# A change to a kernel

A Trainium2 kernel in raw Bass. Each change is traced through the code before it is run; then its result is given, and at the end why.

## The inputs

From the reference program:

~~~python
D_MODEL = 2048
BATCH = 1
SEQ = 256
DEPTH = 2
MEM_TOKENS = 256
EPS = 1e-6
ROPE_THETA = 10000.0
Q_BLOCK = 128
MLA_HEADS = D_MODEL // 256
QK_NOPE_DIM = 128
QK_ROPE_DIM = 64
QK_HEAD_DIM = QK_NOPE_DIM + QK_ROPE_DIM
V_HEAD_DIM = 128
Q_LORA_RANK = D_MODEL // 4
KV_LORA_RANK = D_MODEL // 8
MLA_WIDTH = MLA_HEADS * V_HEAD_DIM
CONV_WIDTH = D_MODEL // 4
CONV_K = 3
MEM_HEADS = 4
MEM_HEAD_DIM = D_MODEL // 16
MEM_WIDTH = MEM_HEADS * MEM_HEAD_DIM
MIX_WIDTH = MLA_WIDTH + CONV_WIDTH + MEM_WIDTH
IN_SPLITS = (Q_LORA_RANK, KV_LORA_RANK, QK_ROPE_DIM, CONV_WIDTH, CONV_WIDTH, CONV_WIDTH, MEM_WIDTH, MIX_WIDTH)
IN_COLS = Q_LORA_RANK + KV_LORA_RANK + QK_ROPE_DIM + 3 * CONV_WIDTH + MEM_WIDTH + MIX_WIDTH
DEPTH_2 = 1
GRID_W = 64
CTX_LEN = 256
N_MIXERS = 3
N_MOD = 6
MLP_HIDDEN = 4 * D_MODEL
NORM_EPS = 1e-6
FNET_GROUPS = 8
FNET_GROUP_DIM = D_MODEL // FNET_GROUPS
HGRN_EXPAND = 128
HGRN_HEADS = D_MODEL // HGRN_EXPAND
HGRN_DK = HGRN_EXPAND
HGRN_CHUNK = 16
def setup_inputs(seed=0):
    out = dict(first_inputs(seed))
    for name, value in second_inputs(seed + 1).items():
        if name != "x":
            out[name + "_2"] = value
    return out
def setup_inputs(seed=0):
    import zlib
    import numpy as np
    out = dict(_drawn_inputs(seed))
    spreads = {}
    factors = {'q_norm_g': 8.0, 'kv_norm_g': 8.0, 'mem_norm_g': 8.0, 'b_mod_2': 6.4, 'norm_g_2': 4.31}
    for name, (base, spread) in spreads.items():
        noise = np.random.default_rng([zlib.crc32(name.encode()), seed]).standard_normal(out[name].shape)
        drawn = base * np.exp(spread * noise) if base else spread * noise
        out[name] = __import__('jax').numpy.asarray(drawn.astype(out[name].dtype))
    for name, factor in factors.items():
        out[name] = (out[name] * factor).astype(out[name].dtype)
    return out
~~~

## The kernel

This version passes the check below. Parts that the changes do not touch are left out, as marked.

~~~python
from contextlib import ExitStack
import concourse.bass as bass
from concourse import mybir
F32 = mybir.dt.float32
F32R = mybir.dt.float32r
I32 = mybir.dt.int32
BF16 = mybir.dt.bfloat16
ALU = mybir.AluOpType
ACT = mybir.ActivationFunctionType
AX_X = mybir.AxisListType.X
P = 128
D = 2048
SEQ = 256
MT = SEQ // P
KT = D // P
DEPTH = 2
HEADS, NOPE, ROPE, VD = 8, 128, 64, 128
# ... lines 18 to 33 left out
UNITW = 2048
RAW = 4
HIR = 4
AHEAD = 3
GROUPS = (
# ... lines 39 to 45 left out
UNIT_AT = [sum(g[3] for g in GROUPS[:i]) for i in range(NG + 1)]
LU = UNIT_AT[-1]
LH = 2 * LU
H_AT = [2 * u for u in UNIT_AT]
G_OF = {name: i for i, name in reversed(list(enumerate(g[0] for g in GROUPS)))}
# ... lines 51 to 65 left out
def dve_reads(l, g):
    return l * len(DVE_READS) + sum(r <= g for r in DVE_READS)
# ... lines 68 to 73 left out
def stage_end(step):
    return min(s + 8 for s in BY_TOKEN if step < s + 8)
# ... lines 76 to 91 stand in the diff
MOD_UNITS = 192
# ... lines 93 to 103 stand in the diff
        if s % 8:
            yield FN_H + s
# ... lines 106 to 119 left out
def mod_plan():
    units, sums, free = {}, {}, -1
    for step in mod_slots():
# ... lines 123 to 125 left out
        if len(units) in MOD_LAST:
# ... lines 127 to 129 left out
            sums[free] = MOD_LAST.index(len(units))
    return units, sums
# ... lines 132 to 140 stand in the diff
TURN_PARTS = (6.28125, 0.001934051513671875, 1.255422830581665e-06, 2.430840251310684e-10)
def half_of(step):
# ... lines 143 to 146 left out
def build_program(nc, x, memt, positions, small, w_in, w_uq, w_ukv, w_mk, w_mv, w_o, post_g,
# ... lines 148 to 150 left out
    with ctx:
        origin = nc.sbuf_base + (-nc.sbuf_base) % 64
        def at(name, shape, kb, dt=F32):
            return nc.alloc_sbuf_tensor_at(name, shape, dt, offset=origin + int(kb * 1024))
        def sem(name):
            return ctx.enter_context(nc.semaphore(name))
# ... lines 157 to 159 left out
        raw = [at(f"raw{i}", [P, UNITW], 64 + 8 * i) for i in range(RAW)]
        wlo = [at(f"wlo{i}", [P, UNITW], 64 + 8 * i, F32R) for i in range(RAW)]
        whi = [at(f"whi{i}", [P, UNITW // 2], 96 + 4 * i, F32R) for i in range(HIR)]
        X = at("X", [P, MT, D], 112)
        A = 128
# ... lines 165 to 178 left out
        otok = at("otok", [P, MT, D], A + 12)
# ... lines 180 to 198 left out
        memx = at("memx", [P, KT, SEQ], 48)
        msq = at("msq", [P, KT, SEQ], 32)
        memh = at("memh", [P, 8, SEQ], A + 28, F32R)
        meml = at("meml", [P, 8, SEQ], A + 36, F32R)
# ... lines 203 to 206 left out
        rowb = at("rowb", [P, D], A + 52)
        cross = at("cross", [P, CT, SEQ], A + 4)
        xhalf = [at(f"xhalf{i}", [P, 2, SEQ], 60 + 2 * i) for i in range(2)]
        pre = at("pre", [P, CT, SEQ], A + 28)
# ... lines 211 to 216 stand in the diff
        early = [at(f"early{i}", [P, 4, 1024], kb, F32R) for i, kb in enumerate((0, 32, 0))]
        m = A + 77
        ident = at("ident", [P, P], m)
# ... lines 220 to 226 stand in the diff
        A1 = at("A1", [P, KT], m + 1.5625)
        S1 = at("S1", [P, KT], m + 1.625)
# ... lines 229 to 231 left out
        sc = at("sc", [P, 96], m + 1.96875)
# ... lines 233 to 235 left out
        OM, OR = 46, 48
# ... lines 237 to 240 left out
        banks = ctx.enter_context(nc.psum_tensor("banks", [P, 8, 512], F32))
        flat_banks = banks.rearrange("p b n -> p (b n)")
        acc = [flat_banks[:, 1024 * i:1024 * (i + 1)] for i in range(2)]
        M = [banks[:, 4 + i, :] for i in range(4)]
        pair = [flat_banks[:, 1024 * i:1024 * (i + 1)] for i in range(4)]
        MODCOL = 480
# ... lines 247 to 256 stand in the diff
        ones_set, pow_set = sem("ones_set"), sem("pow_set")
        rope_step, ang_ready, sin_ready, c_exp, cv_step = map(sem, ("rope_step", "ang_ready", "sin_ready", "c_exp", "cv_step"))
        sq_step, pool_step = sem("sq_step"), sem("pool_step")
        mem_sq, mem_add, mem_sum, mem_ss, mem_rstd, mem_rot, mem_T, mem_row, mem_hi, mem_lo = map(sem, (
            "mem_sq", "mem_add", "mem_sum", "mem_ss", "mem_rstd", "mem_rot", "mem_T", "mem_row", "mem_hi", "mem_lo"))
        x_ss, x_rstd, x_xn, x_T, x_hi, x_lo = map(sem, ("x_ss", "x_rstd", "x_xn", "x_T", "x_hi", "x_lo"))
# ... lines 263 to 265 left out
        kpe_T, swap_in, rope_prod, rope_out, conv_step = map(sem, ("kpe_T", "swap_in", "rope_prod", "rope_out", "conv_step"))
# ... lines 267 to 271 left out
        mod_used, mod_T, mod_out = map(sem, ("mod_used", "mod_T", "mod_out"))
        r_ready, r_T, rows_ready, rows_out = map(sem, ("r_ready", "r_T", "rows_ready", "rows_out"))
        row_in = [sem(f"row_in{i}") for i in range(2)]
        token_done, row_out, x_part = map(sem, ("token_done", "row_out", "x_part"))
        csx_ready, ab_ps, ab_out, ab_val, f_ps, f_pq, f_mix, f_hi, f_lo = map(sem, (
            "csx_ready", "ab_ps", "ab_out", "ab_val", "f_ps", "f_pq", "f_mix", "f_hi", "f_lo"))
# ... lines 278 to 284 stand in the diff
            return ap.rearrange("p h n -> p (h n)")
        def load_unit(sp, u, dst, src):
            if u >= RAW:
                sp.wait_ge(half_used, 2 * (u - RAW) + 2)
# ... lines 289 to 295 stand in the diff
            return raw[u % RAW][:, 0:nk * n].rearrange("p (k n) -> p k n", k=nk)
        def hi_part(step, n):
            for i, s in enumerate(BY_TOKEN):
# ... lines 299 to 301 left out
        def split_hi(act, step):
            u, n = step // 2, half_of(step)
            arrived, n_in = loaded(step)
            act.wait_ge(arrived, n_in)
            if step >= HIR:
                act.wait_ge(half_used, free_after(step))
            nc.scalar.activation(hi_part(step, n), raw[u % RAW][:, (step % 2) * n:(step % 2) * n + n],
                                 ACT.Copy).then_inc(hi_ready, 1)
        def split_lo(dve, step):
            u, n = step // 2, half_of(step)
            dve.wait_ge(hi_ready, step + 1)
            part = slice((step % 2) * n, (step % 2) * n + n)
            nc.vector.tensor_tensor(wlo[u % RAW][:, part], raw[u % RAW][:, part],
                                    hi_part(step, n).bitcast(F32), ALU.subtract).then_inc(lo_ready, 1)
        def mm(o, a, b, start, stop):
            return nc.tensor.matmul(o, a, b, start=start, stop=stop, skip_group_check=True)
        def halves(step, width, nk):
            n = nk * width
            hi = hi_part(step, n).rearrange("p (k n) -> p k n", n=width)
            lo = wlo[step // 2 % RAW][:, (step % 2) * n:(step % 2) * n + n].rearrange("p (k n) -> p k n", n=width)
            return hi, lo
        def fm_half(step, ps, act_in, cols, k0, nk, first, last, width, only=None):
            hi, lo = halves(step, width, nk)
            ah, al = act_in
            for kk in only or range(nk):
                k = k0 + kk
                for t, col in enumerate(cols):
                    o = ps[:, t * SEQ:(t + 1) * SEQ]
                    mm(o, col(hi[:, kk, :]), ah[:, k, :], first and kk == 0 and t % 2 == 0, False)
                    mm(o, col(hi[:, kk, :]), al[:, k, :], False, False)
                    w = mm(o, col(lo[:, kk, :]), ah[:, k, :], False, last and kk == nk - 1)
            return w
        def tm_half(step, ps, act_in, k0, nk, first, last, width, tokens=range(MT)):
            hi, lo = halves(step, width, nk)
# ... lines 336 to 347 left out
        def fp_half(step, ps, k0, nk, first, last):
            hi, lo = halves(step, 256, nk)
# ... lines 350 to 356 left out
        def pair_half(step, b0, k0, nk, first, last):
            hi, lo = halves(step, 512, nk)
# ... lines 359 to 365 left out
        def ukv_half(step, ps, k, first, last):
            hi, lo = halves(step, 512, 1)
# ... lines 368 to 381 left out
        four = [lambda w, t=t: w[:, t * P:(t + 1) * P] for t in range(4)]
# ... lines 383 to 390 left out
        def _(sp):
            mem_w = (w_mk, w_mv)
            def load_mods(step):
                for s in (step, step + 1):
                    if s in MOD_AT:
                        j = MOD_AT[s]
                        if j >= MRING:
                            sp.wait_ge(mod_used, j - MRING + 1)
                        col, groups, j0 = MOD_PASS[pass_of(j)]
                        n, k = P // groups, (j - j0) * (P // groups)
                        sp.dma_start(modw[j % MRING][:, :], w_mod[k:k + n, col:col + 1024 * groups].rearrange(
                            "n (e c) -> n e c", e=groups)).then_inc(mod_in[j % MRING], 16)
            def load_mem(b):
# ... lines 404 to 413 stand in the diff
                       "gate": (w_in[l], C_GATE), "wo": (w_o[l], 0)}
                for g, (name, kind, width, units, nk) in enumerate(GROUPS):
                    for i in range(units):
# ... lines 417 to 423 stand in the diff
                            if l == 0 and i == 3:
                                sp.dma_start(ident[:, :], consts).then_inc(ident_in, 16)
                                sp.dma_start(cv[:, 0:KT], cvec).then_inc(c_in, 16)
                                sp.dma_start(ropev[:, :], rope_c).then_inc(rope_in, 16)
# ... lines 428 to 435 stand in the diff
                                load_mem(b)
                        else:
                            w, c0 = src[name]
                            if name == "gate":
                                of = g - G_OF[name]
# ... lines 441 to 465 left out
            for q in range(4):
                for n in range(8):
                    for i in range(4):
                        u = ML_H // 2 + 32 * q + 4 * n + i
# ... lines 470 to 480 stand in the diff
            nc.gpsimd.memset(sc[:, POW:POW + 2], -0.5).then_inc(pow_set, 1)
            nc.gpsimd.memset(sc[:, EPSC:EPSC + 2], EPS).then_inc(pow_set, 1)
            nc.gpsimd.memset(sc[:, PS:PS + 16], EPS).then_inc(pow_set, 1)
            nc.gpsimd.memset(sc[:, XP:XP + 8], EPS).then_inc(pow_set, 1)
# ... lines 485 to 512 left out
        def _(act):
# ... lines 514 to 524 left out
            def x_squares(stage, t):
                for c in range(2):
                    act.wait_ge(x_new, 2 + 4 * stage + 2 * t + c + 1)
                    nc.scalar.activation(junk[:, 1024 * c:1024 * (c + 1)], X[:, t, 1024 * c:1024 * (c + 1)], ACT.Square, scale=D ** -0.5,
                                         accum_out=sc[:, XP + XN * t + c:XP + XN * t + c + 1]).then_inc(x_part, 1)
                act.wait_ge(x_part, 4 * stage + 2 * t + 2)
            def token_end(stage, t):
                if t == 0:
                    act.wait_ge(token_done, stage + 1)
                else:
# ... lines 535 to 541 stand in the diff
                    act.wait_ge(half_used, l * LH + 4 * (f // 4 - 2) + 3 + f % 4 // 2)
                nc.scalar.activation(memh[:, f % 8, :], mem_tile(l, f), ACT.Copy,
                                     scale=gs[:, KT + f:KT + f + 1]).then_inc(mem_hi, 1)
            act.dma_start(gs[:, :], small[0]).then_inc(small_in, 16)
            act.wait_ge(ones_set, 1)
# ... lines 547 to 560 stand in the diff
                act.dma_start(scratch[i * KT:(i + 1) * KT, :], rows[i][:, :]).then_inc(rows_out, 16)
            def spread_row(i):
                part = scratch[i * KT:(i + 1) * KT, :]
                act.wait_ge(rows_out, 16 * i + 16)
                act.dma_start(rowb[:, :], part.rearrange("k p -> (k p)").partition_broadcast(P)).then_inc(row_in[i], 16)
            def rotary_hi(l, i):
                act.wait_ge(rope_out, l * 5 + i + 1)
                if i == 0:
                    nc.scalar.activation(krh[:, :], kr[:, :], ACT.Copy).then_inc(rope_hi, 1)
                else:
                    nc.scalar.activation(qr[0:64, 2 * i - 2, :], qpe[0:64, i - 1, :], ACT.Copy)
                    nc.scalar.activation(qr[64:128, 2 * i - 1, :], qpe[64:128, i - 1, :], ACT.Copy).then_inc(rope_hi, 1)
            def ended(act, l, g):
# ... lines 574 to 587 left out
                if g in PAIRED:
# ... lines 589 to 591 left out
                        act.wait_ge(conv_out, 2 * l + i + 1)
# ... lines 593 to 611 stand in the diff
                    act.sem_inc(acc_act, 1)
            def latent_normed(l, w):
                act.wait_ge(lat[w]["rstd"], l + 1)
                a = acc[acc_of(G_OF["qlat"] + w)]
# ... lines 616 to 625 left out
            def latent_hi(l, w, nt):
                hi = (qlh, kvh)[w]
                for k in range(nt):
# ... lines 629 to 631 left out
                    nc.scalar.activation(hi[:, k, :], latent_tile(w, k), ACT.Copy, scale=gs[:, 2 * KT + r:2 * KT + r + 1]).then_inc(lat[w]["hi"], 1)
            for l in range(DEPTH):
                base = l * LH
                for s in range(LH):
                    if base + s + AHEAD < stage_end(base + s):
# ... lines 637 to 650 stand in the diff
                        if s == MEM_AT[f]:
                            round_mem(l, f)
                    if l == 0 and s in MSQ_AT:
                        b = MSQ_AT.index(s)
                        four_tiles = slice(4 * b, 4 * b + 4)
                        act.wait_ge(mem_in[b], 16)
                        nc.scalar.activation(flat(msq[:, four_tiles, :]), flat(memx[:, four_tiles, :]), ACT.Square).then_inc(mem_sq, 1)
                    if l == 0 and s == MROW_AT + 1:
# ... lines 659 to 667 stand in the diff
                            if t == MT - 1:
# ... lines 669 to 787 left out
            def whole_squares(j):
                act.wait_ge(acc_dve, DVE1 + 12 + j + 1)
                row_squares([otok[:, t, j * 512:(j + 1) * 512] for t in range(MT)], j)
            for q in range(4):
                base = ML_H + 64 * q
                for s in range(64):
# ... lines 794 to 800 left out
                    if s in (8, 16, 24, 32):
                        j = s // 8 - 1
                        act.wait_ge(half_used, base + s)
                        nc.scalar.activation(cross[:, :, :], banks[:, 4 * (j % 2):4 * (j % 2) + 4, SEQ:], ACT.Copy).then_inc(m_cross, 1)
                        act.wait_ge(m_sq, 4 * q + j + 1)
                        nc.scalar.activation(Yhi[:, 4 * j:4 * j + 4, :], sqr[:, :, :], ACT.Copy).then_inc(m_hi, 1)
                    if q == 2 and s == 40:
                        act.wait_ge(r_T, 2)
                        nc.scalar.activation(rows[1][:, :], M[3][0:KT, 0:P], ACT.Copy).then_inc(rows_ready, 1)
# ... lines 810 to 817 stand in the diff
        @block.vector
        def _(dve):
            def tt(o, a, b, op):
                return nc.vector.tensor_tensor(o, a, b, op)
# ... lines 822 to 835 left out
            def mem_rest(l, f):
                dve.wait_ge(mem_hi, l * KT + f + 1)
                nc.vector.scalar_tensor_tensor(meml[:, f % 8, :], mem_tile(l, f), gs[:, KT + f:KT + f + 1],
                                               memh[:, f % 8, :].bitcast(F32), ALU.mult, ALU.subtract).then_inc(mem_lo, 1)
# ... lines 840 to 864 left out
            def mod_unit(at_step):
                j = MOD_AT[at_step]
                c = pass_of(j)
                _, groups, j0 = MOD_PASS[c]
# ... lines 869 to 881 left out
            def mod_added(at_step):
                if at_step - 1 in MOD_SUM:
                    c = MOD_SUM[at_step - 1]
                    col, groups, _ = MOD_PASS[c]
                    dve.wait_ge(mod_T, c + 1)
                    cols = modT[:, col // P:col // P + 8 * groups].rearrange("p (e t) -> p e t", e=groups)
                    tt(cols, M[3][:, MODCOL:MODCOL + 8 * groups].rearrange("p (t e) -> p e t", e=groups), cols, ALU.add).then_inc(mod_out, 1)
# ... lines 889 to 903 stand in the diff
                scaled_rows(acc[acc_of(G_OF["wo"] + i)], post, i, 2 * (4 * l + i)).then_inc(acc_dve, 1)
            def gate_ended(l, i, part_of):
                g = G_OF["gate"] + i
                two = gate[:, i % 2 * 2:i % 2 * 2 + 2, :]
                part = GATE_PART[i // 2]
                own = slice(4 * part, 4 * part + 4)
                n = l * 4 + i // 2 + 1
                if part_of == 0:
                    if i >= 2:
                        dve.wait_ge(y_lo, l * 4 + i // 2)
                    tt(two, halves_of(g), xhalf[acc_of(g)][:, :, :], ALU.add).then_inc(acc_dve, 1)
                if part_of == 1:
                    dve.wait_ge(g_tanh, 8 * l + i + 1)
                    nc.vector.scalar_tensor_tensor(two, xhalf[acc_of(g)][:, :, :], 1.0, two, ALU.add, ALU.mult).then_inc(x_sum, 1)
                if part_of == 2 and i % 2:
                    dve.wait_ge(x_sum, 8 * l + i + 1)
                    dve.wait_ge(o_out, l * NH + sum(q + PV_LAG <= H_AT[g + 1] for q in QK_AT))
                    nc.vector.scalar_tensor_tensor(flat(gate[:, :, :]), flat(gate[:, :, :]), 0.5, flat(O[:, own, :]),
                                                   ALU.mult, ALU.mult).then_inc(y_val, 1)
                if part_of == 3 and i % 2:
                    dve.wait_ge(y_hi, n)
                    tt(Ylo[:, own, :], gate[:, :, :], Yhi[:, own, :].bitcast(F32), ALU.subtract).then_inc(y_lo, 1)
            def halves_of(g):
                return acc[acc_of(g)].rearrange("p (t e n) -> p t e n", t=2, e=2)[:, :, 0, :]
            def rotary_lo(l, i):
                dve.wait_ge(rope_hi, l * 5 + i + 1)
                if i == 0:
                    w = tt(krl[:, :], kr[:, :], krh[:, :].bitcast(F32), ALU.subtract)
                else:
                    tt(qr[64:128, 2 * i - 2, :], qpe[0:64, i - 1, :], qr[0:64, 2 * i - 2, :].bitcast(F32), ALU.subtract)
                    w = tt(qr[0:64, 2 * i - 1, :], qpe[64:128, i - 1, :], qr[64:128, 2 * i - 1, :].bitcast(F32), ALU.subtract)
                w.then_inc(rope_lo, 1)
            def ended(l, g):
                name = GROUPS[g][0]
                a = acc[acc_of(g)]
                i = g - G_OF[name]
                if name == "ukv" and i == 0:
                    rotary_lo(l, 4)
# ... lines 942 to 954 stand in the diff
                    half = xhalf[acc_of(g)]
                    own = O[:, HEADS + 2 * (i % 2):HEADS + 2 * (i % 2) + 2, :]
                if name == "gc":
                    tt(own, halves_of(g), half[:, :, :], ALU.add).then_inc(acc_dve, 1)
                    dve.wait_ge(acc_dve, dve_reads(l, g))
# ... lines 960 to 980 left out
            def latent_rest(l, w, nt):
                lo, hi = ((qll, qlh), (kvl, kvh))[w]
# ... lines 983 to 989 left out
            def rotary_keys(l):
# ... lines 991 to 994 left out
                tt(kr[:, :], kr[:, :], swap[:, :], ALU.add).then_inc(rope_out, 1)
                dve.wait_ge(rope_out, 5 * l + 1)
            for l in range(DEPTH):
# ... lines 998 to 1003 stand in the diff
                        ended(l - 1, NG - 1)
                        dve.wait_ge(acc_act, act_reads(l - 1, NG - 1))
                        row_sums().then_inc(o_ms, 1)
# ... lines 1007 to 1020 stand in the diff
                        nc.vector.reciprocal(cv[:, 2 * KT:], cv[:, KT:2 * KT]).then_inc(cv_step, 1)
                        dve.wait_ge(cv_step, 2)
                        tt(cv[:, 2 * KT:], cv[:, 2 * KT:], cv[:, 0:KT], ALU.mult).then_inc(cv_step, 1)
                        dve.wait_ge(ident_in, 16)
# ... lines 1025 to 1030 left out
                    for h in range(NH):
# ... lines 1032 to 1040 left out
                        if s == QK_AT[h] + 1:
                            dve.wait_ge(exp_ready, n)
                            nc.vector.reciprocal(sc[:, RINV + 2 * b:RINV + 2 * b + 2], sc[:, RSUM + 2 * b:RSUM + 2 * b + 2]).then_inc(inv_ready, 1)
                    for f in MEM_AT:
                        if s == MEM_AT[f]:
                            mem_rest(l, f)
# ... lines 1047 to 1059 stand in the diff
                                tt(flat(msq[:, 0:half, :]), flat(msq[:, 0:half, :]), flat(msq[:, half:2 * half, :]), ALU.add).then_inc(mem_add, 1)
                    if l == 0 and s == MSUM_AT:
                        dve.wait_ge(mem_sum, 1)
                        nc.vector.tensor_scalar(sc[:, SS:SS + 2], M[0][:, 0:2], 1.0 / D, None, ALU.mult).then_inc(mem_ss, 1)
                    if l == 0 and s == MROW_AT - 1:
                        dve.wait_ge(mem_rstd, 1)
                        dve.wait_ge(ident_in, 16)
                        for t in range(MT):
                            w = nc.vector.tensor_scalar(mrot[:, t, :], ident[:, :], 0.0, sc[:, RS + t:RS + t + 1], ALU.mult, ALU.add)
                        w.then_inc(mem_rot, 1)
                    if s == MK_END:
                        dve.wait_ge(half_used, base + s)
                        dve.wait_ge(mem_row, 1)
# ... lines 1073 to 1079 stand in the diff
                        for f in (2 * (s - X_T_AT[l]), 2 * (s - X_T_AT[l]) + 1):
                            dve.wait_ge(x_hi, l * KT + f + 1)
                            nc.vector.scalar_tensor_tensor(Hlo[:, f, :], M[f % 4][:, 0:SEQ], gs[:, f:f + 1],
                                                           Hhi[:, f, :].bitcast(F32), ALU.mult, ALU.subtract).then_inc(x_lo, 1)
# ... lines 1084 to 1102 left out
                    if l == DEPTH - 1 and s == GATE_ROW[0]:
                        dve.wait_ge(mod_out, 2)
                        tt(R[:, 0:KT], mod(2), ng(1), ALU.mult).then_inc(r_ready, 1)
                        nc.vector.scalar_tensor_tensor(A1[:, :], mod(1), 1.0, ng(0), ALU.add, ALU.mult)
# ... lines 1107 to 1113 stand in the diff
            for t in range(MT):
                token_residual(0, t, acc[acc_of(NG - 1)], post)
                token_norm(0, t)
                nc.vector.tensor_scalar(csx[:, t, :], cs[:, t, :], sc[:, RS + 2 + t:RS + 3 + t], None, ALU.mult).then_inc(csx_ready, 1)
            dve.wait_ge(row_out, 2)
# ... lines 1119 to 1168 left out
            def final_gain(j):
                if j == 0:
                    dve.wait_ge(row_in[1], 16)
                dve.wait_ge(acc_dve, DVE1 + 12 + j + 1)
                for t in range(MT):
                    c = slice(j * 512, (j + 1) * 512)
                    w = tt(fin[:, t, c], otok[:, t, c], rowb[:, c], ALU.mult)
                w.then_inc(fin_step, 1)
            for q in range(4):
                base = ML_H + 64 * q
                for s in range(65 if q < 3 else 64):
                    if s < 64:
                        mod_added(base + s)
                    if s < 64 and base + s + AHEAD < END_H:
                        split_lo(dve, base + s + AHEAD)
                    if q == 0 and s + AHEAD < KT // 2:
                        x2_rest(s + AHEAD)
                    if s < 64:
                        mod_step(base + s)
# ... lines 1188 to 1195 stand in the diff
                        dve.wait_ge(m_cross, n)
                        tt(pre[:, :, :], banks[:, 4 * (j % 2):4 * (j % 2) + 4, 0:SEQ], cross[:, :, :], ALU.add).then_inc(m_pre, 1)
                        dve.wait_ge(m_pre, n)
                        nc.vector.scalar_tensor_tensor(flat(sqr[:, :, :]), flat(pre[:, :, :]), 0.0, flat(pre[:, :, :]),
# ... lines 1200 to 1203 left out
                    if s in (40, 48, 56, 64):
# ... lines 1205 to 1208 left out
                        if q == 0:
                            nc.vector.tensor_copy(part, mine).then_inc(acc_dve, 1)
                        else:
                            dve.wait_ge(acc_dve, DVE1 + 4 * q)
# ... lines 1213 to 1236 stand in the diff
                if n:
                    pe.wait_ge(mod_out, n)
# ... lines 1239 to 1247 left out
            for l in range(DEPTH):
                base = l * LH
                for s in range(LH if l + 1 < DEPTH else LH - 8):
                    if l == 0 and s == MSUM_AT:
                        pe.wait_ge(mem_add, 5)
# ... lines 1253 to 1259 stand in the diff
                            for j in range(groups):
                                i = mm(M[2][:, c0 + j:c0 + groups * KT:groups], alike[:, (e0 + j) * P:(e0 + j + 1) * P],
# ... lines 1262 to 1353 left out
                    name, kind, width, units, nk = GROUPS[g]
                    first, last = s == H_AT[g], s == H_AT[g + 1] - 1
# ... lines 1356 to 1358 left out
                    if name == "mem":
                        j, v = s // 4, s // 2 % 2
                        if l and s in (0, 2):
# ... lines 1362 to 1374 stand in the diff
                        if v:
                            w = tm_half(step, acc[1], (memh, meml), k0 % 8, n, k0 == 0, k0 + n == KT, width)
                        else:
                            w = fm_half(step, acc[0], (memh, meml), four, k0 % 8, n, k0 == 0, k0 + n == KT, width)
                        w.then_inc(half_used, 1)
# ... lines 1380 to 1521 left out
def kernel(**inputs):
# ... lines 1523 to 1532 left out
    half = ROPE // 2
# ... lines 1534 to 1557 left out
~~~

## The check

Each version is built for the chip and then run in the instruction-level simulator with its race detector on. The run must end, and the outputs must be finite and agree with the reference within bounds. A version can fail by a data race, a semaphore race, a deadlock, NaN or inf, wrong values, a read of memory that it has not written, or a refusal by the build. The simulator fills memory that was never written with NaN and refuses most reads of bytes that still belong to an earlier tile.

## Change 1, to the kernel above

~~~diff
--- before.py
+++ after.py
@@ -76,16 +76,18 @@
 GATE_PART = (2, 0, 1, 3)
 QK_AT = [59 + 3 * h for h in range(HEADS)] + [84 + 3 * h for h in range(MH)]
 NH = HEADS + MH
+WARM = 20
 PT_LAG, PV_LAG = 4, 6
 NORM_LAG, T_LAG, HI_LAG, KPE_LAG = 2, 4, 5, 6
 C_CONV = 2 * KT + QLT + KVT
 G_CONST = C_CONV + 3 * CT + 10
-X_SQ_AT = (6, 2)
-X_N_AT = (9, 5)
-X_T_AT = (11, 9)
+X_SQ_AT = ((7, 10), (2, 3))
+X_N_AT = ((12, 13), (5, 6))
+X_T_AT = (14, 9)
 LAT_AT = (H_AT[G_OF["qlat"] + 1], H_AT[G_OF["kvlat"] + 1])
-MSQ_AT = (0, 1, 2, 3)
-MSUM_AT, MROW_AT = 5, 8
+MSQ_AT = (2, 3, 6, 9)
+MADD_AT = (3, 7, 10)
+MSUM_AT, MROW_AT = 11, 13
 MEM_AT = {f: 4 * (f // 4 - 1) + f % 4 // 2 for f in range(4, KT)}
 MEM_HEAD = {f: LH - 10 + 2 * f for f in range(4)}
 MOD_PASS = ((0, 4, 0), (2 * D, 2, 64), (3 * D, 4, 96), (5 * D, 2, 160))
@@ -93,11 +95,14 @@
 MRING = 3
 MOD_LEAD = 4
 M3_BUSY = {q + PV_LAG for q in QK_AT}
-HEAVY = ({21, 24, 26, 28, 30, 31, 32, 33, 39, 40, 41, 42, 44, 46, 48, 49, 51, 52, 54, 55, 56, 63} | set(range(64, 69)) | {72, 77, 84, 91, 98, 119, 126, 133}
+HEAVY = ({21, 24, 26, 28, 30, 31, 32, 33, 39, 40, 41, 42, 44, 45, 46, 48, 49, 51, 52, 54, 55, 56, 63} | set(range(64, 69)) | {72, 77, 84, 91, 98, 119, 126, 133}
          | {e + i for e in (88, 96, 104, 112) for i in range(2)} | {120, 128, 136})
+HEAVY_FIRST = {18}
 def mod_slots():
     for l in range(DEPTH):
         for s in range(LH):
+            if l == 0 and s in HEAVY_FIRST:
+                continue
             if (18 <= s < 139 and s not in HEAVY or l and s in (3, 6, 7)) and l * LH + s < BY_TOKEN[0] - 3:
                 yield l * LH + s
     for s in range(1, 22):
@@ -132,9 +137,11 @@
 MOD_AT, MOD_SUM = mod_plan()
 assert len(MOD_AT) == MOD_UNITS and len(MOD_SUM) == len(MOD_PASS)
 MOD_END = {c: step for step, c in MOD_SUM.items()}
-CV_AT = 6
+CV_AT = (6, 11, 12, 13)
+ANG_AT = (6, 12, 15)
 GATE_ROW = (114, 116, 118, 121)
 assert MOD_END[1] < LH + GATE_ROW[0] and MOD_END[2] < BY_TOKEN[1]
+LAST = (slice(0, D // 2), slice(D // 2, 3 * D // 4), slice(3 * D // 4, D))
 PI = 3.1415925
 INV_TURN = 0.15915494309189535
 ROUNDER = 12582912.0
@@ -211,6 +218,7 @@
         sqr = at("sqr", [P, CT, SEQ], A + 32)
         vtmp = at("vtmp", [P, 4, SEQ], A + 36)
         fin = at("fin", [P, MT, D], A + 36)
+        warm = at("warm", [P, SEQ], A + 54, F32R)
         modw = [at(f"modw{i}", [P, 1024], A + 61 + 4 * i) for i in range(MRING)]
         modacc = at("modacc", [P, 1024], A + 73)
         cs = at("cs", [P, MT, 2 * SEQ], A + 32)
@@ -220,7 +228,7 @@
         ones = at("ones", [P, 8], m + 0.5)
         sel = at("sel", [P, 8], m + 0.53125)
         gs = at("gs", [P, G_CONST], m + 0.5625)
-        alike = at("alike", [P, 6 * P], 32)
+        alike = at("alike", [P, 6 * P], A + 50)
         modT = at("modT", [P, NMOD * KT], m + 0.8125)
         ngs = at("ngs", [P, 4 * KT], m + 1.1875)
         R = at("R", [P, 2 * KT], m + 1.4375)
@@ -247,10 +255,12 @@
         def bank(g):
             return banks[:, g, :]
         raw_in = [sem(f"raw_in{i}") for i in range(RAW)]
-        first_in = sem("first_in")
+        tile_in = [sem(f"tile_in{i}") for i in range(3)]
+        second_in, warm_set = sem("second_in"), sem("warm_set")
         hi_ready, lo_ready, half_used = sem("hi_ready"), sem("lo_ready"), sem("half_used")
         acc_act, acc_dve = sem("acc_act"), sem("acc_dve")
-        ident_in, x_in, small_in, post_in = map(sem, ("ident_in", "x_in", "small_in", "post_in"))
+        ident_in, small_in, post_in = map(sem, ("ident_in", "small_in", "post_in"))
+        x_in = [sem(f"x_in{i}") for i in range(MT)]
         mem_in = [sem(f"mem_in{i}") for i in range(4)]
         memr_in = [sem(f"memr_in{i}") for i in range(2)]
         vec_in, rope_in, c_in, dft_in = map(sem, ("vec_in", "rope_in", "c_in", "dft_in"))
@@ -278,7 +288,8 @@
         x2_xn, x2_T, x2_val, x2_hi, x2_lo = map(sem, ("x2_xn", "x2_T", "x2_val", "x2_hi", "x2_lo"))
         x_copied, x_sum, conv_in, conv_out = map(sem, ("x_copied", "x_sum", "conv_in", "conv_out"))
         sel_set, cv_T, cv_ready = sem("sel_set"), sem("cv_T"), sem("cv_ready")
-        first_hi, first_lo, mem_first = sem("first_hi"), sem("first_lo"), sem("mem_first")
+        first_hi, first_lo = sem("first_hi"), sem("first_lo")
+        mem_first = [sem(f"mem_first{i}") for i in range(3)]
         m_cross, m_pre, m_sq, m_hi, m_lo = map(sem, ("m_cross", "m_pre", "m_sq", "m_hi", "m_lo"))
         fin_step, stored = sem("fin_step"), sem("stored")
         def flat(ap):
@@ -289,7 +300,11 @@
             sp.dma_start(dst, src).then_inc(raw_in[u % RAW], 16)
         def loaded(step):
             u = step // 2
-            return (first_in, 16) if step == 0 else (raw_in[u % RAW], 16 * (u // RAW + 1))
+            return (second_in, 16) if step == 2 else (raw_in[u % RAW], 16 * (u // RAW + 1))
+        def tile_loaded(k):
+            return (raw_in[0] if k == 3 else tile_in[k], 16)
+        def first_part(sems, k):
+            return (sems[1], k // 2 + 1) if k % 2 else (sems[0], k // 2 + 1)
         def weight_rows(w, k0, nk, c0, n):
             return w[k0 * P:(k0 + nk) * P, c0:c0 + n].rearrange("(k p) n -> p k n", p=P)
         def slot(u, nk, n):
@@ -404,10 +419,12 @@
                 sp.dma_start(memr[:, b % 2, :, :], memt[4 * b:4 * b + 4].rearrange("k p n -> p k n")).then_inc(memr_in[b % 2], 16)
             def load_memx(b):
                 sp.dma_start(memx[:, 4 * b:4 * b + 4, :], memt[4 * b:4 * b + 4].rearrange("k p n -> p k n")).then_inc(mem_in[b], 16)
+            for k in range(4):
+                sp.dma_start(memx[:, k, :], memt[k]).then_inc(mem_in[0] if k == 3 else mem_first[k], 16)
+                sp.dma_start(raw[0][:, 512 * k:512 * (k + 1)], w_mk[0][k * P:(k + 1) * P, 0:512]).then_inc(tile_loaded(k)[0], 16)
             for i in range(2):
-                sp.dma_start(memx[:, 2 * i:2 * i + 2, :], memt[2 * i:2 * i + 2].rearrange("k p n -> p k n")).then_inc((mem_first, mem_in[0])[i], 16)
-                sp.dma_start(raw[0][:, 1024 * i:1024 * (i + 1)].rearrange("p (k n) -> p k n", k=2),
-                             weight_rows(w_mk[0], 2 * i, 2, 0, 512)).then_inc((first_in, raw_in[0])[i], 16)
+                sp.dma_start(raw[1][:, 1024 * i:1024 * (i + 1)].rearrange("p (k n) -> p k n", k=2),
+                             weight_rows(w_mv[0], 2 * i, 2, 0, 512)).then_inc((second_in, raw_in[1])[i], 16)
             for l in range(DEPTH):
                 src = {"qlat": (w_in[l], C_Q), "kvlat": (w_in[l], C_KV), "gc": (w_in[l], C_GC), "uq": (w_uq[l], 0),
                        "ukv": (w_ukv[l], 0), "xin": (w_in[l], C_XIN), "gb": (w_in[l], C_GB), "qmem": (w_in[l], C_QM),
@@ -417,7 +434,7 @@
                         at_unit = UNIT_AT[g] + i
                         u = l * LU + at_unit
                         if kind == "MEM":
-                            if u:
+                            if u > 1:
                                 load_unit(sp, u, slot(u, nk, width), weight_rows(mem_w[i % 2][l], i // 2 * nk, nk, 0, width))
                             if l == 0 and 1 <= i < 4:
                                 load_memx(i)
@@ -428,8 +445,9 @@
                                 sp.dma_start(pos[:, :], positions.partition_broadcast(P)).then_inc(rope_in, 16)
                                 sp.dma_start(modT[:, :], bmod).then_inc(vec_in, 16)
                                 sp.dma_start(ngs[:, :], ng2).then_inc(vec_in, 16)
-                            if l == 0 and i == 4:
-                                sp.dma_start(X[:, :, :], x.rearrange("(t p) d -> p t d", p=P)).then_inc(x_in, 16)
+                            if l == 0 and i in (4, 5):
+                                t = i - 4
+                                sp.dma_start(X[:, t, :], x[t * P:(t + 1) * P, :]).then_inc(x_in[t], 16)
                             if l and at_unit in (2, 4):
                                 b = at_unit // 2 + 1
                                 sp.wait_ge(mem_lo, l * KT + 4 * (b - 1))
@@ -470,11 +488,11 @@
                         w = w_mlp_in[:, D * q:D * (q + 1)] if n < 4 else w_mlp_out[D * q:D * (q + 1), :]
                         load_unit(sp, u, slot(u, 4, 512), weight_rows(w, 4 * i, 4, 512 * (n % 4), 512))
                         load_mods(2 * u - MOD_LEAD)
-            for i in range(2 * MT):
+            for i in range(len(LAST) * MT):
                 sp.wait_ge(x_new, 10 + i + 1)
-                t, c = i // 2, slice(i % 2 * (D // 2), (i % 2 + 1) * (D // 2))
+                t, c = i // len(LAST), LAST[i % len(LAST)]
                 sp.dma_start(out[t * P:(t + 1) * P, c], X[:, t, c]).then_inc(stored, 16)
-            sp.wait_ge(stored, 32 * MT)
+            sp.wait_ge(stored, 16 * len(LAST) * MT)
         @block.gpsimd
         def _(pool):
             nc.gpsimd.memset(ones[:, :], 1.0).then_inc(ones_set, 1)
@@ -535,7 +553,7 @@
                     act.wait_ge(half_used, BY_TOKEN[stage] + 8)
             def round_mem(l, f):
                 if l == 0:
-                    act.wait_ge(mem_first if f < 2 else mem_in[f // 4], 16)
+                    act.wait_ge(mem_first[f] if f < 3 else mem_in[f // 4], 16)
                 else:
                     act.wait_ge(memr_in[f // 4 % 2], 16 * (f // 8 + 1))
                 if f >= 8:
@@ -547,14 +565,13 @@
             act.wait_ge(pow_set, 4)
             nc.scalar.activation(junk[:, 0:8], ones[:, :], ACT.Copy)
             act.wait_ge(small_in, 16)
-            round_mem(0, 0)
-            act.wait_ge(first_in, 16)
-            nc.scalar.activation(whi[0][:, 0:512], raw[0][:, 0:512], ACT.Copy).then_inc(first_hi, 1)
-            round_mem(0, 1)
-            nc.scalar.activation(whi[0][:, 512:1024], raw[0][:, 512:1024], ACT.Copy).then_inc(hi_ready, 1)
-            for f in range(2, 4):
-                round_mem(0, f)
-            split_hi(act, 1)
+            for k in range(4):
+                round_mem(0, k)
+                arrived, n_in = tile_loaded(k)
+                act.wait_ge(arrived, n_in)
+                done, _ = first_part((first_hi, hi_ready), k)
+                nc.scalar.activation(whi[k // 2][:, 512 * (k % 2):512 * (k % 2) + 512], raw[0][:, 512 * k:512 * (k + 1)],
+                                     ACT.Copy).then_inc(done, 1)
             split_hi(act, 2)
             def write_row(i):
                 act.wait_ge(rows_ready, i + 1)
@@ -593,19 +610,20 @@
                     nc.scalar.activation(xhalf[acc_of(g)][:, :, :], a.rearrange("p (t e n) -> p t e n", t=2, e=2)[:, :, 1, :],
                                          ACT.Copy).then_inc(x_copied, 1)
                 if name == "uq":
-                    rotary_hi(l, i)
+                    act.wait_ge(rope_out, l * 5 + i + 1)
                     for b in range(4):
                         w = nc.scalar.activation(swap[32 * b:32 * b + 32, :], a[32 * (b ^ 1):32 * (b ^ 1) + 32, 512:768], ACT.Copy)
                     w.then_inc(swap_in, 1)
                     nc.scalar.activation(flat(O[:, 2 * i:2 * i + 2, :]), a[:, 0:512], ACT.Copy).then_inc(acc_act, 1)
+                    rotary_hi(l, i)
                 if name == "ukv":
-                    if i == 0:
-                        rotary_hi(l, 4)
                     nc.scalar.activation(V[:, :, 256 * i:256 * i + 256],
                                          a[:, 512:1024].rearrange("p (t n) -> p t n", t=MT), ACT.Copy)
                     if i == 3:
                         act.wait_ge(rope_out, l * 5 + 5)
                     nc.scalar.activation(flat(kn[:, 2 * i:2 * i + 2, :]), a[:, 0:512], ACT.Copy).then_inc(acc_act, 1)
+                    if i == 0:
+                        rotary_hi(l, 4)
                 if name == "wo":
                     row_squares([a[:, t * 512:(t + 1) * 512] for t in range(MT)], i)
                     act.wait_ge(row_sq, 2 * (4 * l + i) + 2)
@@ -637,14 +655,14 @@
                         split_hi(act, base + s + AHEAD)
                     if l and s == 0:
                         ended(act, l - 1, NG - 1)
-                    if l == 0 and s == 20:
+                    if l == 0 and s == ANG_AT[1]:
                         act.wait_ge(ang_ready, 1)
                         nc.scalar.activation(sinT[:, :], ang[:, 0, :], ACT.Sin).then_inc(sin_ready, 1)
                         nc.scalar.activation(cosT[:, :], ang[:, 1, :], ACT.Sin).then_inc(sin_ready, 1)
-                    if l == 0 and s == CV_AT:
+                    if l == 0 and s == CV_AT[0]:
                         act.wait_ge(c_in, 16)
                         nc.scalar.activation(cv[:, KT:2 * KT], cv[:, 0:KT], ACT.Exp, scale=-1.0).then_inc(c_exp, 1)
-                    if l == 0 and s == CV_AT + 3:
+                    if l == 0 and s == CV_AT[3]:
                         act.wait_ge(cv_T, 1)
                         nc.scalar.activation(cvx[:, :], M[2][:, 0:96], ACT.Copy).then_inc(cv_ready, 1)
                     for f in MEM_AT:
@@ -659,9 +677,9 @@
                         act.wait_ge(mem_T, 1)
                         nc.scalar.activation(mrow[:, :], M[1][:, 0:SEQ], ACT.Copy).then_inc(mem_row, 1)
                     for t in range(MT):
-                        if s == X_SQ_AT[l] + t:
+                        if s == X_SQ_AT[l][t]:
                             if l == 0:
-                                act.wait_ge(x_in, 16)
+                                act.wait_ge(x_in[t], 16)
                             else:
                                 act.wait_ge(x_new, 2 * l - 1 + t)
                             square(t, 2 * l + t + 1)
@@ -810,8 +828,8 @@
                         write_row(1)
                     if q == 2 and s == 43:
                         spread_row(1)
-                    if q == 3 and s in (41, 49, 57):
-                        whole_squares(s // 8 - 5)
+                    if q == 3 and s in (41, 49, 61):
+                        whole_squares((s - 41) // 8)
             for t in range(MT):
                 act.wait_ge(row_out, 4 + t + 1)
                 row_square(otok[:, t, 1536:], 3, t)
@@ -889,15 +907,14 @@
             def mod_step(at_step):
                 if at_step in MOD_AT:
                     mod_unit(at_step)
-            mem_rest(0, 0)
-            dve.wait_ge(first_hi, 1)
-            tt(wlo[0][:, 0:512], raw[0][:, 0:512], whi[0][:, 0:512].bitcast(F32), ALU.subtract).then_inc(first_lo, 1)
-            mem_rest(0, 1)
-            dve.wait_ge(hi_ready, 1)
-            tt(wlo[0][:, 512:1024], raw[0][:, 512:1024], whi[0][:, 512:1024].bitcast(F32), ALU.subtract).then_inc(lo_ready, 1)
-            mem_rest(0, 2)
-            mem_rest(0, 3)
-            split_lo(dve, 1)
+            nc.vector.memset(warm[:, :].bitcast(F32), 1.0).then_inc(warm_set, 1)
+            for k in range(4):
+                mem_rest(0, k)
+                made, n_made = first_part((first_hi, hi_ready), k)
+                dve.wait_ge(made, n_made)
+                done, _ = first_part((first_lo, lo_ready), k)
+                c = slice(512 * (k % 2), 512 * (k % 2) + 512)
+                tt(wlo[0][:, 512 * k:512 * (k + 1)], raw[0][:, 512 * k:512 * (k + 1)], whi[k // 2][:, c].bitcast(F32), ALU.subtract).then_inc(done, 1)
             split_lo(dve, 2)
             def wo_ended(l, i):
                 dve.wait_ge(post_in, 16 * l + 16)
@@ -942,13 +959,14 @@
                 if g in DVE_READS and name != "mem":
                     dve.wait_ge(half_used, l * LH + H_AT[g + 1])
                 if name == "uq":
-                    rotary_lo(l, i)
-                    dve.wait_ge(swap_in, 5 * l + i + 2)
                     o = qpe[:, i, :]
                     tt(o, a[:, 512:768], cosT[:, :], ALU.mult).then_inc(acc_dve, 1)
+                    dve.wait_ge(swap_in, 5 * l + i + 2)
                     tt(swap[:, :], swap[:, :], sinT[:, :], ALU.mult).then_inc(rope_prod, 1)
                     dve.wait_ge(rope_prod, 5 * l + i + 2)
+                    dve.wait_ge(acc_dve, dve_reads(l, g))
                     tt(o, o, swap[:, :], ALU.add).then_inc(rope_out, 1)
+                    rotary_lo(l, i)
                     dve.wait_ge(rope_out, 5 * l + i + 2)
                 if g in PAIRED:
                     dve.wait_ge(x_copied, paired(l, g))
@@ -998,6 +1016,8 @@
                 base = l * LH
                 for s in range(LH):
                     mod_added(base + s)
+                    if s == H_AT[G_OF["wo"]] + 3:
+                        gate_ended(l, 7, 3)
                     if base + s + AHEAD < stage_end(base + s):
                         split_lo(dve, base + s + AHEAD)
                     if l and s == 0:
@@ -1007,14 +1027,14 @@
                         dve.wait_ge(o_rstd, l)
                         dve.wait_ge(acc_dve, dve_reads(l - 1, NG - 1))
                         residual(l - 1)
-                    if l == 0 and s == 18:
+                    if l == 0 and s == ANG_AT[0]:
                         angles()
-                    if l == 0 and s == 21:
+                    if l == 0 and s == ANG_AT[2]:
                         dve.wait_ge(sin_ready, 2)
                         step(nc.vector.tensor_scalar(sinT[:, :], sinT[:, :], ropev[:, 1:2], None, ALU.mult), n_rope + 1)
                         step(tt(cosT[:, :], cosT[:, :], cosT[:, :], ALU.mult), n_rope + 2)
                         step(nc.vector.tensor_scalar(cosT[:, :], cosT[:, :], -2.0, 1.0, ALU.mult, ALU.add), n_rope + 3)
-                    if l == 0 and s == CV_AT + 1:
+                    if l == 0 and s == CV_AT[1]:
                         dve.wait_ge(c_exp, 1)
                         nc.vector.tensor_scalar(cv[:, KT:2 * KT], cv[:, KT:2 * KT], 1.0, None, ALU.add).then_inc(cv_step, 1)
                         dve.wait_ge(cv_step, 1)
@@ -1047,13 +1067,12 @@
                     for f in MEM_HEAD:
                         if s == MEM_HEAD[f] and l + 1 < DEPTH:
                             mem_rest(l + 1, f)
-                    if l == 0 and s in MSQ_AT:
-                        i = MSQ_AT.index(s)
-                        if i:
-                            dve.wait_ge(mem_sq, i + 1)
-                            if i > 1:
-                                dve.wait_ge(mem_add, i - 1)
-                            tt(flat(msq[:, 0:4, :]), flat(msq[:, 0:4, :]), flat(msq[:, 4 * i:4 * i + 4, :]), ALU.add).then_inc(mem_add, 1)
+                    if l == 0 and s in MADD_AT:
+                        i = MADD_AT.index(s) + 1
+                        dve.wait_ge(mem_sq, i + 1)
+                        if i > 1:
+                            dve.wait_ge(mem_add, i - 1)
+                        tt(flat(msq[:, 0:4, :]), flat(msq[:, 0:4, :]), flat(msq[:, 4 * i:4 * i + 4, :]), ALU.add).then_inc(mem_add, 1)
                         if i == 3:
                             for n, half in ((3, 2), (4, 1)):
                                 dve.wait_ge(mem_add, n)
@@ -1073,7 +1092,7 @@
                         tt(mkT[:, :, :], acc[0].rearrange("p (t n) -> p t n", n=SEQ),
                            mrow[:, :].unsqueeze(1).broadcast_to([P, MH, SEQ]), ALU.mult).then_inc(acc_dve, 1)
                     for t in range(MT):
-                        if s == X_N_AT[l] + t:
+                        if s == X_N_AT[l][t]:
                             dve.wait_ge(x_rstd, l + 1)
                             nc.vector.tensor_scalar(xn[:, t, :], X[:, t, :], sc[:, RS + 2 + t:RS + 3 + t], None, ALU.mult).then_inc(x_xn, 1)
                     if X_T_AT[l] <= s < X_T_AT[l] + KT // 2:
@@ -1107,7 +1126,7 @@
                         nc.vector.tensor_scalar(S1[:, :], mod(0), float(SEQ), None, ALU.mult)
                     for i in range(8):
                         part_of = s - H_AT[G_OF["gate"] + i + 1]
-                        if 1 <= part_of < 4:
+                        if 1 <= part_of < (3 if i == 7 else 4):
                             gate_ended(l, i, part_of)
             dve.wait_ge(acc_dve, DVE0 - 1)
             dve.wait_ge(dft_in, 16)
@@ -1188,8 +1207,8 @@
                     if q == 2 and s == 2:
                         dve.wait_ge(mod_out, 4)
                         tt(R[:, KT:], mod(5), ng(3), ALU.mult).then_inc(r_ready, 1)
-                    if q == 3 and s in (42, 50, 58):
-                        final_gain(s // 8 - 5)
+                    if q == 3 and s in (42, 50, 61):
+                        final_gain((s - 42) // 8 if s < 61 else 2)
                     if s in (8, 16, 24, 32):
                         j = s // 8 - 1
                         n = 4 * q + j + 1
@@ -1213,24 +1232,42 @@
                             tt(part, mine, part, ALU.add).then_inc(acc_dve, 1)
             dve.wait_ge(acc_dve, DVE1 + 12)
             dve.wait_ge(fin_step, 3)
-            c = slice(3 * 512, D)
+            last = slice(3 * 512, D)
             for t in range(MT):
                 if t == 0:
                     dve.wait_ge(token_done, 3)
                 else:
                     dve.wait_ge(half_used, END_H)
-                tt(otok[:, t, c], pair[3][:, t * 512:(t + 1) * 512], otok[:, t, c], ALU.add).then_inc(row_out, 1)
+                tt(otok[:, t, last], pair[3][:, t * 512:(t + 1) * 512], otok[:, t, last], ALU.add).then_inc(row_out, 1)
                 dve.wait_ge(row_out, 4 + t + 1)
-                tt(fin[:, t, c], otok[:, t, c], rowb[:, c], ALU.mult).then_inc(fin_step, 1)
+                tt(fin[:, t, last], otok[:, t, last], rowb[:, last], ALU.mult).then_inc(fin_step, 1)
                 dve.wait_ge(row_sq, 2 * (4 * DEPTH + 4 + 3) + t + 1)
                 nc.vector.tensor_reduce(sc[:, OM + t:OM + t + 1], sc[:, PS + PN * t:PS + PN * t + PN], AX_X, ALU.add).then_inc(o_ms, 1)
                 dve.wait_ge(fin_step, 3 + t + 1)
                 dve.wait_ge(o_rstd, DEPTH - 1 + 4 + t + 1)
-                for half in (slice(0, D // 2), slice(D // 2, D)):
-                    nc.vector.scalar_tensor_tensor(X[:, t, half], fin[:, t, half], sc[:, OR + t:OR + t + 1], X[:, t, half],
+                for c in LAST:
+                    nc.vector.scalar_tensor_tensor(X[:, t, c], fin[:, t, c], sc[:, OR + t:OR + t + 1], X[:, t, c],
                                                    ALU.mult, ALU.add).then_inc(x_new, 1)
         @block.tensor
         def _(pe):
+            def first_tile(k):
+                hi, lo = halves(k // 2, 512, 2)
+                made, n_made = first_part((first_hi, hi_ready), k)
+                pe.wait_ge(mem_hi, k + 1)
+                pe.wait_ge(made, n_made)
+                for t, col in enumerate(four):
+                    mm(acc[0][:, t * SEQ:(t + 1) * SEQ], col(hi[:, k % 2, :]), memh[:, k, :], k == 0 and t % 2 == 0, False)
+                pe.wait_ge(mem_lo, k + 1)
+                for t, col in enumerate(four):
+                    mm(acc[0][:, t * SEQ:(t + 1) * SEQ], col(hi[:, k % 2, :]), meml[:, k, :], False, False)
+                made, n_made = first_part((first_lo, lo_ready), k)
+                pe.wait_ge(made, n_made)
+                for t, col in enumerate(four):
+                    w = mm(acc[0][:, t * SEQ:(t + 1) * SEQ], col(lo[:, k % 2, :]), memh[:, k, :], False, False)
+                return w
+            pe.wait_ge(warm_set, 1)
+            for _ in range(WARM):
+                mm(M[3][:, 0:SEQ], warm[:, 0:P], warm[:, :], True, True)
             pe.wait_ge(ones_set, 1)
             def sums_read(at_step):
                 n = sum(t < at_step for t in MOD_SUM)
@@ -1253,7 +1290,7 @@
                         for t in range(MT):
                             i = mm(M[0][:, t:t + 1], msq[:, 0, t * P:(t + 1) * P], ones[:, 0:1], True, True)
                         i.then_inc(mem_sum, 1)
-                    if l == 0 and s == CV_AT + 2:
+                    if l == 0 and s == CV_AT[2]:
                         pe.wait_ge(cv_step, 3)
                         pe.wait_ge(sel_set, 1)
                         for c0, e0, groups in ((0, 0, 4), (64, 4, 2)):
@@ -1362,13 +1399,9 @@
                             pe.wait_ge(acc_act, act_reads(l - 1, NG - 2 + v))
                             pe.wait_ge(acc_dve, dve_reads(l - 1, NG - 2 + v))
                         k0 = 4 * j + s % 2 * n
-                        if step == 0:
-                            pe.wait_ge(mem_lo, 1)
-                            pe.wait_ge(first_lo, 1)
-                            fm_half(step, acc[0], (memh, meml), four, 0, n, True, False, width, [0])
-                            pe.wait_ge(mem_lo, 2)
-                            pe.wait_ge(lo_ready, 1)
-                            fm_half(step, acc[0], (memh, meml), four, 0, n, False, False, width, [1]).then_inc(half_used, 1)
+                        if step < 2:
+                            first_tile(2 * step)
+                            first_tile(2 * step + 1).then_inc(half_used, 1)
                             continue
                         pe.wait_ge(mem_lo, l * KT + k0 + n)
                         pe.wait_ge(lo_ready, step + 1)
~~~

### Trace

1. The diff in order.
   - Schedule constants for x, msq, mem row, cv and angles.
   - Mod slots 45 (both layers) and 18 (layer 0) removed.
   - New `LAST`; `warm` at A+54; `alike` moves from 32 to A+50.
   - Semaphores `tile_in`, `second_in`, `warm_set`, and lists `x_in` and `mem_first`.
   - SP: unit 0 and the first four memx tiles load per tile, unit 1 by halves; x loads per token.
   - ACT and DVE: the first two steps split per tile; uq/ukv rotary order; `gate_ended(l, 7, 3)` earlier in its iteration.
   - Tail: whole squares and final gain at 61; three stores per token.
   - PE: `first_tile` and 20 warm matmuls into M[3].

2. First loads. For k=0..2, memx goes to `mem_first[k]` and weights to `tile_in[k]`; for k=3 they go to `mem_in[0]` and `raw_in[0]`. Each semaphore gets one 16 here. Unit 1 gives `second_in` 16 (columns 0..1023) and `raw_in[1]` 16. `loaded(2)` returns `(second_in, 16)` and `loaded(3)` returns `(raw_in[1], 16)`. `if u > 1` skips the old loads of units 0 and 1. Unit 4 later raises `raw_in[0]` to 32, which `16 * (4 // 4 + 1)` expects. Could the square of batch 0 read memx tile 1 before it lands, waiting only `mem_in[0]`? ACT already waited `mem_first[f]` for f=0,1,2 in `round_mem`, earlier on the same queue. That closes.

3. First split. `first_part((first_hi, hi_ready), k)` gives first_hi 1, hi_ready 1, first_hi 2, hi_ready 2 for k=0..3. `split_hi(act, 2)` makes hi_ready 3. The DVE side yields first_lo 1, lo_ready 1, first_lo 2, lo_ready 2, then 3. `whi[k // 2]` columns 512*(k%2) hold steps 0 and 1; `wlo[0]` covers 0..2047. DVE waits `mem_hi` k+1 before the weight part, and ACT issues `round_mem` first, so no cycle arises.

4. `first_tile`. The mode is `halves(k // 2, 512, 2)`, tile k%2. Start is set only for k=0, t=0 and t=2, the first matmul in banks 0 and 1. Columns t=1 and t=3 find cleared bits and overwrite, as the Trainium skill's PSUM page states. Each product waits for its own operands: hi by `made`, memh by `mem_hi`, meml by `mem_lo`, lo by first_lo or lo_ready. Steps 0 and 1 each raise half_used once, giving 2, which unit 4's load expects.

5. Warm matmuls. `warm` is 256 fp32 = 1 KiB, A+54..A+55, written by a DVE memset through an fp32 view, then `warm_set`. PE waits for it, so no NaN is read. M[3] is bank 7, touched later on the same engine first. rowb (A+52..A+60) overlays it, but its DMA follows `rows_out`, which follows a PE transpose long after. Whether the builder objects to float32r fed from an fp32 memset is not stated by the Trainium skill.

6. `alike` takes 3 KiB at A+50..A+53. fin (A+36..A+52) and rowb come far later. Its writer and the tensors of lines 165 to 178 and 180 to 198 are left out, so this location cannot be fully tested. Leaving 32 matters: msq (32..48) is now read until PE step 11, while cv products run at steps 11 and 12.

7. msq chain. ACT squares at 2, 3, 6, 9; DVE adds at 3, 7, 10 waiting `mem_sq` 2, 3, 4. The adds raise mem_add 1, 2, 3, then the two folds wait 3 and 4 and give 4 and 5. PE at 11 waits 5. DVE at 11 reads M[0] after `mem_sum`. DVE at 12 makes mrot; ACT at 14 reads M[1] after `mem_T`. No engine waits on a later step of its own.

8. x chain. x tokens load at i=4 and 5, after half_used 2 and 4. ACT squares at 7 and 10 wait `x_in[t]`. DVE normalises at 12 and 13, and transposes are consumed from 14. Could a transpose overwrite M[1] at 14 while ACT copies mrow at 14? DVE's second normalisation at 13 follows `split_lo` of step 16, which shows only that ACT reached iteration 13. Before the change, the same chain at 10 showed ACT past the mrow copy at 9. So that incidental order is lost. Whether PE waits `mem_row` before its first transposes stands in lines 1262 to 1353, left out. The same holds for cvx in M[2] (ACT at 13, transpose f=2 near 15) and `cv_ready`. M[0] stays ordered: its DVE read at 11 precedes `x_xn` at 12. This remains open, not proven.

9. cv and angles. ACT exp at 6, DVE at 11 waits `c_exp`, PE at 12 waits `cv_step` 3, ACT at 13 waits `cv_T`. Angles: DVE 6, ACT 12, DVE 15. SP issues the constants at i=3 with no slot wait, so step 6 gets them. No deadlock shows.

10. uq. ACT still waits rope_out 5l+i+1 before writing swap, now directly. DVE reads swap after swap_in 5l+i+2, and `dve_reads(l, g)` orders the product before the in-place sum. `rotary_lo(l, i)` waits rope_hi from ACT's `rotary_hi(l, i)`, which needs only rope_out 5l+i+1 of the previous sum. No cycle. qpe slot i-1 differs from slot i.

11. ukv i=0: ACT evacuates kn, then runs `rotary_hi(l, 4)`; DVE's `rotary_lo(l, 4)` still waits it. Gate 7 part 3 runs once at the same s, ahead of the weight split; part 4 exclusion for i==7 prevents a second y_lo.

12. Tail. `whole_squares` arguments are 0, 1, 20//8=2; `final_gain` 0, 1, 2. Accumulation of j=2 is issued at s=56, before 61; j=3 is in the tail. DVE raises x_new three times per token, SP waits 11..16, and `stored` reaches 96 = 16*3*2. `LAST` covers 0..2047 without overlap.

13. Mod slots. Three slots are removed; the asserts of 192 units and MOD_END depend on left-out limits and `MOD_LAST`. The ring and `mod_used` counts follow MOD_AT itself, so both sides move together.

14. Forecast. Counts, operand coverage and wait order of the new opening all close; the riskiest new access that closes is PE reading `memh` and `whi` per tile, ordered by `mem_hi` and first_hi/hi_ready. The remaining doubt is the M[1] and M[2] reuse at steps 14 and 15, a possible bank race whose deciding waits are not printed; explicit handshakes `mem_row` and `cv_ready` exist for those reads. No certain failure follows from printed lines, so a pass is the likelier outcome, with a data race next.

Verdict before the run: it passes the check (chance of passing: 62 in 100).

### Result

The version failed with a data race.

~~~text
PsumBankConflict: PSUM bank conflict (core 0): DVE READ(banks) and the earlier Activation READ(banks) both use PSUM bank 1, partitions 0-31, and nothing orders them: the earlier instruction is Activation instruction #119 and engine DVE is only synchronized with Activation instructions through #117.
Prior Instruction I-1483 : ACT Activation out=[dt.float32@swap_84_set+8192:[[256, 32], [1, 256]]] in=[dt.float32@banks_set+512:[[4096, 32], [1, 256]], 0, 1, 0] func=ActivationFunctionType.Copy 
Current Instruction I-4229 : DVE TensorTensor wait:S[half_used]>=42 out=[dt.float32@qpe_80_set:[[1024, 128], [1, 256]]] in=[dt.float32@banks_set+512:[[4096, 128], [1, 256]], dt.float32@cosT_93_set:[[256, 128], [1, 256]]] op=AluOpType.mult  update:S[acc_dve]++1
~~~

## Trying a fix

The message names two reads of PSUM bank 1, partitions 0-31: the earlier Activation copy into `swap` and the DVE product into `qpe` with `cosT`. Destination offset 8192 is 32 rows of 256, so the copy is `b == 1`, reading `a[0:32, 512:768]`. Offset 512 in `banks` starts bank 1. DVE's wait, `half_used` 42, only says that the matmuls are done; it knows ACT through #117, while the copy is #119. The old code waited `swap_in` 5 * l + i + 2 before this product. Change 1 moved that wait below it, leaving the two readers unordered; step 10 checked only `swap` itself. A repair can order the product after the last swap copy, which raises `swap_in`. Putting the wait back first does this and keeps the later rotary rounding. ACT's following copy reads `a[:, 0:512]`, the other bank. In `ukv` the printed DVE code reads no accumulator.

~~~diff
--- before.py
+++ after.py
@@ -961,6 +961,6 @@
                 if name == "uq":
                     o = qpe[:, i, :]
+                    dve.wait_ge(swap_in, 5 * l + i + 2)
                     tt(o, a[:, 512:768], cosT[:, :], ALU.mult).then_inc(acc_dve, 1)
-                    dve.wait_ge(swap_in, 5 * l + i + 2)
                     tt(swap[:, :], swap[:, :], sinT[:, :], ALU.mult).then_inc(rope_prod, 1)
                     dve.wait_ge(rope_prod, 5 * l + i + 2)
~~~

All four ACT reads of `a[:, 512:768]` complete before `swap_in` rises, so the DVE product can no longer meet them, for every `uq` group in both layers. No count changes. ACT's copies need `rope_out` 5 * l + i + 1, raised before this group's wait, so no cycle forms. The remaining risk is a fault behind this one: the gate 7 reorder, the new tail or a left-out wait. A pass is likelier. Chance of passing: 79 in 100.

The patched version passed the check.

The run confirms that restoring the wait clears the message and that nothing else fails the check; the patched version was not run on a chip. The patch cures the fault and gives up only the overlap of DVE's cosine product with ACT's `swap` copies. The try's "step 10 checked only `swap` itself" is false: that step also checked the product before the in-place sum, and cycles.

## Why change 1 failed

The deciding rule is in the message and in the Trainium skill's PSUM page: two engines may not access one bank × quadrant at once, reads included. In the passing kernel the `swap_in` wait stood directly before the product and kept the two readers apart.

That page measured overlapping ScalarE and VectorE reads on trn2: `PSUM_COLLISION` on 20/20 executes and mostly wrong data. This kernel was not run on a chip.

The trace in hindsight. Step 10 failed. It noted "DVE reads swap after swap_in 5l+i+2, and `dve_reads(l, g)` orders the product before the in-place sum", so it checked SBUF (`swap`, `qpe`) and cycles only. It assumed that the moved product needed nothing from ACT.

Step 8 looked for bank conflicts in M[1] and M[2] instead. The patched version keeps those lines and passes, so the check found no unordered access there; the waits in question stand in lines that are left out.

Step 6's "at steps 11 and 12" holds: with `CV_AT = (6, 11, 12, 13)`, DVE's `ALU.mult` on `cv` is at 11 and PE's matmuls from `alike` are at 12. Step 11 names the wrong part: `1 <= part_of < (3 if i == 7 else 4)` drops part 3 for `i == 7`, and part 4 was never called; its conclusion of a single `y_lo` stands. Step 14's "No certain failure follows from printed lines" falls with step 10.

To carry over. When a change moves a PSUM read ahead of a semaphore wait, check whether that wait also kept another engine's accesses to the same bank and quadrant apart, reads included, since two reads collide as well.
